# A change to a kernel

A Trainium2 kernel in raw Bass. Each change is traced through the code before it is run; then its result is given, and at the end why.

## The inputs

From the reference program:

~~~python
D_MODEL = 1024
BATCH = 1
SEQ = 512
DEPTH = 2
DEC_BATCH = 8
DEC_SEQ = 4
PAST_LEN = 2048
PAGE_SIZE = 128
N_A_LAYERS = DEPTH // 2
N_B_LAYERS = DEPTH - N_A_LAYERS
A_INNER = 2 * D_MODEL
A_HEADS = 4
A_HEAD_DIM = A_INNER // A_HEADS
A_QK_BLOCK = 4
CONV_W = 4
A_CHUNK = 64
A_PROJ_W = 4 * A_INNER + 2 * A_HEADS
B_HEADS = 16
B_KV_HEADS = 4
B_HEAD_DIM = D_MODEL // B_HEADS
B_GROUP = B_HEADS // B_KV_HEADS
B_WIDTH = B_HEADS * B_HEAD_DIM
N_BRANCH = 3
B_PROJ_W = 2 * B_WIDTH + N_BRANCH * B_HEADS
KV_PROJ_W = N_BRANCH * 2 * B_KV_HEADS * B_HEAD_DIM
ROPE_DIM = B_HEAD_DIM // 4
ROPE_THETA = 500000.0
CMP_LEN = 32
CMP_STRIDE = 16
CMP_HID = 2 * B_HEAD_DIM
SEL_BLOCK = 64
SEL_TOPN = 16
WINDOW = 512
Q_BLOCK = 128
FORCE_BONUS = 1e3
RMS_EPS = 1e-6
NEG = -1e30
kernel_name = "yoco_mlstm_nsa_decoder_step"
~~~

The reference program's inputs, by name, type and shape:

~~~text
x_prompt: float32 [1, 512, 1024]
x_sample: float32 [8, 4, 1024]
cache_kv_cmp: float32 [160, 128, 2, 4, 64]
cache_kv_sel: float32 [160, 128, 2, 4, 64]
cache_kv_win: float32 [8, 512, 2, 4, 64]
state_C: float32 [1, 8, 4, 512, 512]
state_n: float32 [1, 8, 4, 512]
state_m: float32 [1, 8, 4]
state_conv: float32 [1, 8, 3, 2048]
page_table: int32 [8, 16]
c_prompt: float32 [1, 1024]
c_sample: float32 [8, 1024]
a_norm_g: float32 [1, 1024]
a_ada_w: float32 [1, 1024, 3072]
a_ada_b: float32 [1, 3072]
a_w_in: float32 [1, 1024, 8200]
a_gate_b: float32 [1, 2, 4]
a_conv_w: float32 [1, 4, 2048]
a_conv_b: float32 [1, 2048]
a_wq: float32 [1, 512, 4, 4]
a_wk: float32 [1, 512, 4, 4]
a_hnorm_g: float32 [1, 4, 512]
a_skip: float32 [1, 2048]
a_w_out: float32 [1, 2048, 1024]
kv_norm_g: float32 [1024]
kv_ada_w: float32 [1024, 2048]
kv_ada_b: float32 [2048]
w_kv: float32 [1024, 1536]
kv_knorm_g: float32 [3, 64]
cmp_w1: float32 [2, 32, 64, 128]
cmp_b1: float32 [2, 128]
cmp_w2: float32 [2, 128, 64]
b_norm_g: float32 [1, 1024]
b_ada_w: float32 [1, 1024, 3072]
b_ada_b: float32 [1, 3072]
b_w_in: float32 [1, 1024, 2096]
b_qnorm_g: float32 [1, 64]
b_w_out: float32 [1, 1024, 1024]
~~~

## The kernel

This version passes the check below. Parts that the changes do not touch are left out, as marked.

~~~python
from contextlib import ExitStack
import concourse.bass as bass
import numpy as np
from concourse import mybir
from concourse.alu_op_type import AluOpType as ALU
F32 = mybir.dt.float32
I32 = mybir.dt.int32
ACT = mybir.ActivationFunctionType
AX = mybir.AxisListType
P = 128
D = 1024
KD = D // P
# ... lines 13 to 16 left out
TT = TP // P
AI, AH, AD = 2048, 4, 512
CW = 4
KH = AD // P
# ... lines 21 to 42 left out
def constants():
# ... lines 44 to 68 left out
    one9 = np.zeros((P, NS + 1)); one9[:, 0] = 1
# ... lines 70 to 109 left out
    at, cols = {}, 0
    order = [n for n in parts if n not in early] + list(early)
    for name in order:
        at[name] = (cols, parts[name][1])
        cols += parts[name][0].shape[1]
    return np.concatenate([parts[n][0] for n in order], 1), at, at[early[0]][0]
def allocator(nc, ctx, phase=""):
    def sb(name, shape, dt=F32):
        return ctx.enter_context(nc.sbuf_tensor(phase + name, list(shape), dt))
    def ps(name, shape):
        return ctx.enter_context(nc.psum_tensor(phase + name, list(shape), F32))
# ... lines 121 to 126 left out
    def sem(name):
        if not held:
            ctx.callback(give_back)
        held.append(nc.alloc_semaphore(phase + name))
        return held[-1]
    return sb, ps, sem
def hold(eng, sem, value, passed):
    eng.wait_ge(sem, value)
# ... lines 135 to 137 left out
def phase_inputs(nc, I, S):
    with ExitStack() as ctx:
        sb, ps, sem = allocator(nc, ctx, "start_")
# ... lines 141 to 158 left out
        bank = ps("bank", [P, 8, 512])
        (s_const, s_c, s_vec, s_x, s_conv, s_gw, s_n0, s_m0) = [sem(n) for n in (
            "const_in", "c_in", "vec_in", "x_in", "conv_in", "gate_in", "n0_in", "m0_in")]
        ada_in = [sem("ada_in0"), sem("ada_in1")]
        vec_t, vec_ok, c_tr, c_ok = sem("vec_transposed"), sem("vec_copied"), sem("c_transposed"), sem("c_copied")
        x_tr, x_ok = sem("x_transposed"), sem("x_copied")
        ada_mm, ada_cp, ada_tr, ada_ok = sem("ada_products"), sem("ada_copied"), sem("ada_transposed"), sem("ada_taken")
        pe_passed = sem("pe_passed")
        cv_tr, cv_ok = sem("conv_transposed"), sem("conv_copied")
        sq_ok, sum_ok, std_ok, rstd_ok = sem("squared"), sem("sums"), sem("std"), sem("rstd_ok")
        xn_ok, h_ok, hs_ok = sem("x_normed"), sem("h_prompt"), sem("h_sample")
        g_mm, g_li, g_abs, g_ln, g_rows, g_exp = [sem(n) for n in (
            "gate_products", "gate_raw", "gate_abs", "gate_log", "gate_rows", "gate_exp")]
        col_tr, col_ok, mb_mm, mb_ok, mb_exp = [sem(n) for n in (
            "columns_transposed", "columns_copied", "max_spread", "max_copied", "old_weights")]
        out_m, spill, next_in = sem("m_out"), sem("x_spilled"), sem("next_in")
        C = S.C
# ... lines 176 to 179 left out
        def _(sp):
# ... lines 181 to 197 left out
            for name, pairs in (("a_ada_w", 3), ("kv_ada_w", 2), ("b_ada_w", 3)):
                w = I[name] if len(I[name].shape) == 2 else I[name].rearrange("o k n -> (o k) n")
                w = w.rearrange("(k p) n -> p k n", p=P)
                with sp.Fori(0, pairs) as i:
                    for s in range(2):
                        sp.wait_ge(ada_mm, (i + done) * 2 + s + 1)
                        sp.dma_start(ada_w[:, s, :, :], w[:, :, bass.ds(i * 1024 + s * 512, 512)]).then_inc(
# ... lines 205 to 209 left out
            for s, region in ((0, 0), (1, 1)):
                sp.wait_ge(ada_mm, 2 + 15 + s)
                sp.dma_start(ada_w[:, s, :, :], w_next[:, :, region * AI:region * AI + AD]).then_inc(next_in, 16)
# ... lines 213 to 225 left out
        def _(pe):
# ... lines 227 to 255 left out
            for k in range(16):
                last = pe.transpose(bank[:, 6, 9 * k:9 * k + 9], S.n0[:, k * P:(k + 1) * P], ident[0:9, 0:9])
# ... lines 258 to 313 left out
        def _(act):
# ... lines 315 to 321 left out
            act.dma_start(S.n0[1:, :], I["state_n"].rearrange("o n h d -> (o n) (h d)")).then_inc(s_n0, 16)
# ... lines 323 to 358 left out
        def _(dve):
# ... lines 360 to 380 left out
            def ada(first, end, norms):
                with dve.Fori(first, end) as i:
                    for s in range(2):
                        dve.wait_ge(ada_tr, i * 2 + s + 3)
                        dve.tensor_tensor(S.ada[:, bass.ds(i * 8 + 4 * s, 4), :],
                                          bank[:, 4 + s, 0:36].rearrange("p (m n) -> p m n", m=4),
                                          bc(S.vec[:, bass.ds(i * 8 + 4 * s, 4)], 2, 9), ALU.add).then_inc(ada_ok, 1)
                dve.drain()
                for j, sc, g in norms:
                    dve.scalar_tensor_tensor(S.gs[:, j], S.ada[:, sc:sc + 8, :], 1.0, bc(S.vec[:, g:g + 8], 2, 9), ALU.add,
# ... lines 391 to 397 left out
            dve.tensor_tensor(hs, hs, bc(S.ada[:, 0:8, 1:], 3, TS_), ALU.add).then_inc(hs_ok, 1)
            ada(3, 5, ((1, 32, 72),))
            dve.wait_ge(g_mm, 1)
            for g, b, r in ((0, 2, LI), (1, 6, LF)):
                dve.tensor_scalar(rows[:, r, 0:TP], bank[0:AH, b, :], gate_b[:, g:g + 1], None, ALU.add)
                last = dve.tensor_scalar(rows[:, r, TP:T], bank[0:AH, 3, SS * (g + 1):SS * (g + 2)], gate_b[:, g:g + 1], None,
                                         ALU.add)
# ... lines 405 to 408 left out
            dve.tensor_tensor_scan(rows[:, B, :], C("keep"), rows[:, LF, :], 0.0, ALU.mult, ALU.add)
# ... lines 410 to 418 left out
            dve.tensor_tensor_scan(m_ext[:, 0:T], C("cut"), rows[:, V, :], -BIG, ALU.add, ALU.max)
            dve.tensor_copy(m_ext[:, T:], m0[:, 1:])
            dve.drain()
            dve.tensor_tensor(rows[:, LN, :], m_ext[:, 0:T], rows[:, B, :], ALU.add)
# ... lines 423 to 435 left out
            dve.tensor_copy(S.w_old9[:, :], bank[0:9, 7, 64:64 + AH])
# ... lines 437 to 447 left out
def phase_mlstm(nc, I, S):
    with ExitStack() as ctx:
        sb, ps, sem = allocator(nc, ctx, "mlstm_")
# ... lines 451 to 457 left out
        v = sb("v", [P, TT, AD]); vs = sb("vs", [P, AD])
        og = sb("og", [P, TT, AD]); ogs = sb("ogs", [SS, AD])
        kw = sb("kw", [P, TT, AD]); kwd = sb("kwd", [P, P])
# ... lines 461 to 463 left out
        cring = sb("cring", [P, 3, KH, AD])
        cg = sb("cg", [P, KH, 27])
        cur = sb("cur", [P, 3, 5]); curv = sb("curv", [P, 7, KH]); cur_old = sb("cur_old", [P, NS])
        den = sb("den", [P, 5]); ssum = sb("ssum", [P, 5]); junk = sb("junk", [P, AD])
        xs_e = sb("xs_e", [SS, SS]); st_s = sb("st_s", [SS, SS])
        bank = ps("bank", [P, 8, 512])
# ... lines 470 to 473 left out
        strips = flat(kt[:, :, :], "pkt")[:, 0:AD]
        o_strips = flat(acc[:, :, :], "pkx")[:, 0:AD]
        names = """sts_ok xc_mm xc_ok hist_ok acc_ok xconv_ok v_mm v_ok conv_tr convst_ok cg_ok
            z_mm z_ok o_mm o_ok bd_ok q_mm q_ok qks_mm qs_ok k_mm k_ok kw_mm kw_ok s_mm st_ok
            ss_mm decay_arg decay_ok den_mm num_mm num_ok cp_mm cp_ok n_mm n_ok kwn_ok outer_mm c_new nums_mm strips_ok vs_mm vs_ok os_mm os_ok
            total_mm hx_ok sum_ok hn_ok hns_ok hn_tr hn_used hns_tr hns_used act_ok""".split()
        E = {n: sem(n) for n in names}
        w_in = [sem("w_in0"), sem("w_in1")]
        c_in = [sem(f"c_in{i}") for i in range(3)]
        c_out, c_free, conv_free, act_free = [sem(n) for n in ("c_out", "c_free", "conv_free", "act_free")]
        outs, conv_out, act_out, next_in, rep_in = [sem(n) for n in ("small_out", "conv_out", "act_out", "next_in", "rep_in")]
        pool_passed, pe_passed = sem("pool_passed"), sem("pe_passed")
        convst = sb("convst", [27, AD])
        C = S.C
        PAIR = 2 * KH
        RING = NS + 1
        LOADS = [[n for n in range(NS) if n % 3 == s] for s in range(3)]
        big = ([(E["xc_ok"], 4, i) for i in range(4)] + [(E["v_ok"], 5, i) for i in range(4)]
# ... lines 492 to 506 stand in the diff
        w_dram = I["a_w_in"][0].rearrange("(k p) n -> p k n", p=P)
        c_dram = I["state_C"].rearrange("o n h (k p) e -> p (o n h) k e", p=P)
        cs_dram = I["o_Cs"].rearrange("o n h (k p) e -> p (o n h) k e", p=P)
        cp_dram = I["o_Cp"].rearrange("o n h (k p) e -> p (o n h) k e", p=P)
        @block.sync
        def _(sp):
# ... lines 513 to 515 left out
            for slot in w_in:
                sp.sem_inc(slot, 16)
            def load(h, slot, region, busy, count):
                sp.wait_ge(busy, count)
                sp.dma_start(win[:, slot, :, :], w_dram[:, :, bass.ds(h * AD + region * AI, AD)]).then_inc(w_in[slot], 16)
            def of_head(h):
                load(h, 0, 3, E["xc_mm"], h * 4 + 4)
                load(h, 1, 2, E["v_mm"], h * 5 + 5)
                for n in range(NS):
                    sp.wait_ge(c_free, h * RING + n + 1)
                    sp.dma_start(cring[:, n % 3, :, :], c_dram[:, bass.ds(h + n * AH, 1), :, :].rearrange(
                        "p a k e -> p (a k) e")).then_inc(c_in[n % 3], 16)
            with sp.Fori(0, AH - 1) as h:
                of_head(h)
                load(h + 1, 0, 0, E["z_mm"], h * PAIR + PAIR)
                load(h + 1, 1, 1, E["o_mm"], h * 5 + 5)
            of_head(AH - 1)
            wo = I["a_w_out"][0].rearrange("(k p) n -> p k n", p=P)
            for slot, (busy, n) in enumerate(((E["z_mm"], PAIR), (E["o_mm"], 5))):
                sp.wait_ge(busy, AH * n)
                sp.dma_start(S.stage[:, slot * KD * 512:(slot + 1) * KD * 512].rearrange("p (k n) -> p k n", k=16),
                             wo[:, :, slot * 256:(slot + 1) * 256]).then_inc(next_in, 16)
            sp.wait_ge(next_in, 32)
            sp.wait_ge(rep_in, 16 * (KH - 1))
            sp.wait_ge(E["n_ok"], AH + 1)
            sp.dma_start(I["o_np"].rearrange("o n h d -> (o n) (h d)"), S.n0[0:1, :]).then_inc(outs, 16)
            sp.dma_start(I["o_ns"].rearrange("o n h d -> (o n) (h d)"), S.n0[1:, :]).then_inc(outs, 16)
            sp.wait_ge(outs, 32)
        @block.gpsimd
        def _(pool):
# ... lines 546 to 548 left out
            with pool.Fori(0, AH) as h:
                hold(pool, E["sts_ok"], h + 1, pool_passed)
                hist = xpad[:, :, XW:].rearrange("p k (n x) -> p k n x", n=NS)
                c0 = S.conv0[:, bass.ds(h * (KH * 24), KH * 24)].rearrange("p (k n j) -> p k n j", k=KH, n=NS)
# ... lines 553 to 560 left out
                pool.dma_start(I["o_convp"][0, 0, :, bass.ds(h * AD, AD)], convst[0:3, :]).then_inc(conv_out, 16)
                pool.dma_start(I["o_convs"].rearrange("o n j c -> (o n j) c")[:, bass.ds(h * AD, AD)],
# ... lines 563 to 565 left out
                for n in range(NS):
                    if n > 1:
                        hold(pool, E["outer_mm"], h * 32 + 4 * (n - 1), pool_passed)
                    pool.tensor_scalar(kwn[:, n % 2, :], kwd[:, :], C("seq_of")[:, n:n + 1], None, ALU.mult).then_inc(
# ... lines 570 to 572 left out
                    if n > 0:
                        hold(pool, E["c_new"], h * 32 + 4 * n, pool_passed)
                        pool.dma_start(cs_dram[:, bass.ds(h + (n - 1) * AH, 1), :, :].rearrange("p a k e -> p (a k) e"),
# ... lines 576 to 578 left out
                pool.dma_start(cs_dram[:, bass.ds(h + (NS - 1) * AH, 1), :, :].rearrange("p a k e -> p (a k) e"),
                               cring[:, (NS - 1) % 3, :, :]).then_inc(c_out, 16)
                hold(pool, c_out, h * (16 * RING) + 16 * NS, c_free)
                hold(pool, E["cp_ok"], h * 4 + 4, pool_passed)
                pool.dma_start(cp_dram[:, bass.ds(h, 1), :, :].rearrange("p a k e -> p (a k) e"),
                               cring[:, NS % 3, :, :]).then_inc(c_out, 16)
                hold(pool, E["act_ok"], h + 1, pool_passed)
                pool.dma_start(S.act_scratch[:, bass.ds(h * KH, KH), :], szt[:, :, :]).then_inc(act_out, 16)
                hold(pool, c_out, h * (16 * RING) + 16 * RING, c_free)
                hold(pool, act_out, h * 16 + 16, act_free)
        @block.tensor
        def _(pe):
# ... lines 591 to 602 stand in the diff
                    if p >= 2:
# ... lines 604 to 610 stand in the diff
                    for o, at in ((take_big("xc", i), 0), (take_small("xc", i), HALF)):
                        for k in range(KD):
                            last = pe.matmul(o[:, 0:HALF], win[:, 0, k, i * P:(i + 1) * P], S.h[:, k, at:at + HALF],
                                             start=(k == 0), stop=(k == KD - 1))
# ... lines 615 to 621 left out
                pe.wait_ge(w_in[1], h * 32 + 16)
                sample_strips(take_small("vs"), 1, E["vs_mm"])
# ... lines 624 to 629 left out
                pe.matmul(take_small("vfold"), C("fold4"), strips, start=True, stop=True).then_inc(E["v_mm"], 1)
                pe.wait_ge(E["cg_ok"], h + 1)
                o = take_small("conv")
# ... lines 633 to 637 left out
                o_s = take_small("qks")
# ... lines 639 to 643 left out
                for j, (kind, mm) in enumerate((("q", E["q_mm"]), ("k", E["k_mm"]))):
                    for i in range(KH):
                        o = take_big(kind, i)
                        pe.matmul(o, bd[:, j, i, :], xconv[:, i, 0:TP], start=True, stop=True).then_inc(mm, 1)
                o = take_small("kwd")
# ... lines 649 to 651 left out
                for a in range(TT):
                    o = take_big("kw", a)
# ... lines 654 to 657 left out
                def gate_z(j):
                    i, half = j // 2, j % 2
                    o = take_small("z", j)
# ... lines 661 to 664 left out
                def gate_o(i):
                    o = take_small("o", i)
# ... lines 667 to 673 left out
                def state(n):
                    pe.wait_ge(c_in[n % 3], h * 16 * len(LOADS[n % 3]) + 16 * (LOADS[n % 3].index(n) + 1))
                    if n == 0:
                        pe.wait_ge(E["qs_ok"], h + 1)
                    for k in range(KH):
                        last = pe.matmul(bank[k * SS:(k + 1) * SS, 6, :], qn[:, k, n * SS:(n + 1) * SS], cring[:, n % 3, k, :],
                                         start=(n == 0), stop=(n == NS - 1), skip_group_check=True)
                    last.then_inc(E["nums_mm"], 1)
                    pe.wait_ge(E["kwn_ok"], h * 8 + n + 1)
                    if n == 0:
                        pe.wait_ge(E["v_ok"], h * 5 + 5)
                    for k in range(KH):
                        o = take_big("outer", n * KH + k)
                        pe.matmul(o, kwn[k * SS:(k + 1) * SS, n % 2, :], vs[k * SS:(k + 1) * SS, :], start=True,
                                  stop=True).then_inc(E["outer_mm"], 1)
                pe.wait_ge(w_in[0], h * 32 + 32)
                for j in range(PAIR):
                    gate_z(j)
                    if j % 2 == 1:
                        state(j // 2)
                pe.wait_ge(w_in[1], h * 32 + 32)
                sample_strips(take_small("os"), 1, E["os_mm"])
                for i in range(TT):
                    gate_o(i)
                    state(TT + i)
# ... lines 699 to 701 left out
                o = take_small("ss")
# ... lines 703 to 711 left out
                hold(pe, E["sts_ok"], h + 2, pe_passed)
# ... lines 713 to 726 left out
                for a in range(TT):
                    o = take_big("num", a)
                    for s in range(a + 1):
                        w = st[:, XE[s] + (a - s) * P:XE[s] + (a - s + 1) * P]
# ... lines 731 to 748 stand in the diff
                    for a in range(TT):
                        last = pe.transpose(o[:, a * P:(a + 1) * P], og[:, a, i * P:(i + 1) * P], ident)
                    last.then_inc(E["hn_tr"], 1)
                o = take_small("hns")
                hold(pe, E["hns_ok"], h + 1, pe_passed)
# ... lines 754 to 759 stand in the diff
                act.wait_ge(E["sts_ok"], h + 1)
                for i in range(KH):
                    act.wait_ge(E["xc_mm"], h * 4 + i + 1)
                    second = bank[:, b_small("xc", i), 0:HALF]
                    act.copy(xpad[:, i, CW - 1:CW - 1 + HALF], bank[:, b_big("xc", i), 0:HALF])
# ... lines 765 to 769 left out
                act.copy(strips, bank[:, b_small("vs"), :]).then_inc(E["vs_ok"], 1)
# ... lines 771 to 779 left out
                act.copy(convst[:, :], bank[0:27, b_small("conv"), :]).then_inc(E["convst_ok"], 1)
# ... lines 781 to 783 left out
                for i in range(KH):
                    act.wait_ge(E["k_mm"], h * 4 + i + 1)
                    act.mul(kt[:, i, 0:TP], bank[:, b_big("k", i), :], AD ** -0.5).then_inc(E["k_ok"], 1)
# ... lines 787 to 790 left out
                for j in range(PAIR):
                    act.wait_ge(E["z_mm"], h * PAIR + j + 1)
                    at = j % 2 * HALF
                    act.activation(szt[:, j // 2, at:at + HALF], bank[:, b_small("z", j), 0:HALF], ACT.Silu).then_inc(E["z_ok"], 1)
                act.wait_ge(E["os_mm"], h + 1)
                act.copy(o_strips, bank[:, b_small("os"), :]).then_inc(E["os_ok"], 1)
                for i in range(TT + 1):
                    act.wait_ge(E["o_mm"], h * 5 + i + 1)
                    o = bank[:, b_small("o", i), :]
                    if i < TT:
                        act.activation(og[:, i, :], o, ACT.Sigmoid).then_inc(E["o_ok"], 1)
                    else:
                        act.activation(ogs[:, :], o[0:SS, :], ACT.Sigmoid).then_inc(E["o_ok"], 1)
# ... lines 804 to 808 left out
                act.activation(ssum[0:SS, TT:TT + 1], ssum[0:SS, TT:TT + 1], ACT.Sqrt, scale=1.0 / AD,
# ... lines 810 to 814 left out
                act.activation(ssum[:, 0:TT], ssum[:, 0:TT], ACT.Sqrt, scale=1.0 / AD, bias=C("eps")[:, 0:1]).then_inc(
                    E["sum_ok"], 1)
                act.wait_ge(c_free, h * RING + RING)
                for i in range(KH):
                    act.wait_ge(E["cp_mm"], h * 4 + i + 1)
                    act.copy(cring[:, NS % 3, i, :], bank[:, b_big("cp", i), :]).then_inc(E["cp_ok"], 1)
        @block.vector
        def _(dve):
            dve.memset(qn[:, :, :], 0.0)
            dve.drain()
            dve.sem_inc(E["sts_ok"], 1)
            dve.sem_inc(E["n_ok"], 1)
            dve.sem_inc(E["hns_used"], 1)
            dve.sem_inc(E["hn_used"], 4)
            with dve.Fori(0, AH) as h:
                dve.tensor_copy(cur[:, :, 0:TT], S.cols[:, bass.ds(h, 1), :, 0:TT].rearrange("p o j a -> p (o j) a"))
                dve.tensor_copy(cur[0:SS, :, TT:TT + 1], S.cols[0:SS, bass.ds(h, 1), :, TT:TT + 1].rearrange(
                    "p o j a -> p (o j) a"))
                dve.tensor_copy(cur_old[:, :], S.w_old[:, bass.ds(h, 1), :].rearrange("p o n -> p (o n)"))
                dve.tensor_copy(curv[:, :, :], S.vec[:, 88:200].rearrange("p (r k) -> p r k", k=16)[:, :, bass.ds(h * KH, KH)])
                for j in range(2):
                    dve.tensor_tensor(bd[:, j].rearrange("p k (g c) -> p k g c", c=4),
                                      bc(S.wq[:, j, bass.ds(h * KH, KH), :], 2, 32),
# ... lines 838 to 842 left out
                for j in range(CW):
                    for i in range(KH):
                        if j == 0:
                            dve.tensor_scalar(acc[:, i, 0:w], xpad[:, i, 0:w], curv[:, 0, i:i + 1], None, ALU.mult)
                        else:
                            dve.scalar_tensor_tensor(acc[:, i, 0:w], xpad[:, i, j:j + w], curv[:, j, i:i + 1],
                                                     acc[:, i, 0:w], ALU.mult, ALU.add)
# ... lines 850 to 855 left out
                dve.tensor_copy(vs[:, :], bank[:, b_small("vfold"), :]).then_inc(E["v_ok"], 1)
                dve.wait_ge(E["cg_ok"], h + 1)
                for s in range(TT):
                    dve.tensor_scalar(xe[:, XE[s]:XE[s] + TP - s * P], S.mb[:, bass.ds(h, 1), s * P:TP].rearrange("p o t -> p (o t)"),
                                      cur[:, 0, s:s + 1], 0.0, ALU.subtract, ALU.max)
                dve.tensor_scalar(xs_e[:, :], S.mb[0:SS, bass.ds(h, 1), TP:T].rearrange("p o t -> p (o t)"), cur[0:SS, 0, TT:TT + 1], 0.0,
# ... lines 862 to 864 left out
                o = bank[:, b_small("qks"), 0:KH * SS].rearrange("p (k s) -> p k s", k=KH)
                dve.tensor_copy(qt[:, :, TP:T], o)
                dve.tensor_scalar(kt[:, :, TP:T], bank[:, b_small("qks"), KH * SS:2 * KH * SS].rearrange("p (k s) -> p k s", k=KH),
                                  AD ** -0.5, None, ALU.mult)
                o4 = o.rearrange("p k (n t) -> p k n t", n=NS)
                qd = qn[:, :, :].rearrange("p k (n x) -> p k n x", n=NS)[:, :, :, 0:TS_]
                for k in range(KH):
                    dve.tensor_tensor(qd[:, k], o4[:, k], S.w_inter[:, bass.ds(h, 1), :].rearrange(
# ... lines 873 to 875 left out
                n0h = S.n0t[:, bass.ds(h * (KH * 9), KH * 9)].rearrange("p (k n) -> p k n", k=KH)[:, :, 1:9]
# ... lines 877 to 880 left out
                dve.tensor_copy(cur[:, 1, TT:TT + 1], S.cols[:, bass.ds(h, 1), 1, TT:TT + 1].rearrange("p o a -> p (o a)"))
                dve.drain()
                dve.wait_ge(E["kw_mm"], h * 5 + 1)
                dve.tensor_scalar(kwd[:, :], bank[:, b_small("kwd"), 0:P], AD ** -0.5, cur[:, 1, TT:TT + 1], ALU.mult,
                                  ALU.mult).then_inc(E["kw_ok"], 1)
                for i in range(TT):
                    dve.wait_ge(E["kw_mm"], h * 5 + i + 2)
                    dve.tensor_scalar(kw[:, i, :], bank[:, b_big("kw", i), :], AD ** -0.5, cur[:, 1, i:i + 1], ALU.mult,
# ... lines 889 to 894 left out
                for n in range(NS):
                    for k in range(KH):
                        dve.wait_ge(E["outer_mm"], h * 32 + n * KH + k + 1)
                        c = cring[:, n % 3, k, :]
                        dve.scalar_tensor_tensor(c, c, cur_old[:, n:n + 1], bank[:, b_big("outer", n * KH + k), :],
                                                 ALU.mult, ALU.add).then_inc(E["c_new"], 1)
                dve.wait_ge(E["ss_mm"], h + 1)
                dve.tensor_tensor(st_s[:, :], bank[0:SS, b_small("ss"), 0:SS], xs_e[:, :], ALU.mult)
# ... lines 903 to 907 left out
                dve.drain().then_inc(E["sts_ok"], 1)
# ... lines 909 to 927 left out
                for a in range(TT):
                    dve.wait_ge(E["num_mm"], h * 4 + a + 1)
                    dve.scalar_tensor_tensor(og[:, a, :], bank[:, b_big("num", a), :], den[:, a:a + 1], og[:, a, :],
# ... lines 931 to 937 left out
                    dve.tensor_scalar(xconv[:, i, :], xconv[:, i, :], curv[:, 6, i:i + 1], None, ALU.mult)
                dve.wait_ge(E["sum_ok"], h * 2 + 2)
                dve.reciprocal(ssum[:, 0:TT], ssum[:, 0:TT])
                dve.drain()
# ... lines 942 to 953 stand in the diff
                                             xconv[:, i, 0:TP], ALU.mult, ALU.add).then_inc(E["hn_used"], 1)
                dve.wait_ge(E["hns_tr"], h + 1)
                for i in range(KH):
                    last = dve.scalar_tensor_tensor(xconv[:, i, TP:T], bank[:, b_small("hns"), i * SS:(i + 1) * SS],
                                                    curv[:, 5, i:i + 1], xconv[:, i, TP:T], ALU.mult, ALU.add)
# ... lines 959 to 964 stand in the diff
    dve.tensor_tensor(t, x, x, ALU.mult)
    dve.drain()
    s = ss[0:rows, 0:tiles * heads]
    dve.tensor_reduce(s, t.rearrange("p a h d -> p (a h) d"), AX.X, ALU.add)
# ... lines 969 to 987 left out
    dve.tensor_tensor(x2, parts[2], parts[3], ALU.add)
    dve.drain()
def phase_project(nc, I, S):
    with ExitStack() as ctx:
        sb, ps, sem = allocator(nc, ctx, "proj_")
# ... lines 993 to 995 left out
        at = KD * T + (TT + 1) * BW
# ... lines 997 to 1002 left out
        ss = sb("ss", [P, 5 * 8])
        rstd = sb("rstd", [P, T])
        norm_g = sb("norm_g", [P, 4, BD])
        strips = sb("strips", [P, 512])
# ... lines 1007 to 1013 stand in the diff
        C = S.C
        chunks = [("kv", b) for b in range(3)] + [("q", b) for b in range(2)] + [("z", b) for b in range(2)]
        items = ([(E["kv_ok"], b * 5 + a + 1) for b in range(3) for a in range(TT)]
                 + [(E["q_ok"], b * 5 + a + 1) for b in range(2) for a in range(TT)] + [(E["z_ok"], i + 1) for i in range(8)]
                 + [(E["g_ok"], i + 1) for i in range(5)])
        n_before = {"kv": 0, "q": 12, "z": 20, "g": 28}
        trs = ([("k", br, pr) for br in (1, 2) for pr in range(2)] + [("ks",)] + [("q", hp) for hp in range(8)] + [("qs",)])
        block = ctx.enter_context(nc.Block())
        def bank_of(kind, i):
            return bank[:, (n_before[kind] + i) % 4, :]
        @block.sync
        def _(sp):
            wo = I["a_w_out"][0].rearrange("(k p) n -> p k n", p=P)
            slot_k16 = [wring[:, s, :].rearrange("p (k n) -> p k n", k=16) for s in range(2)]
# ... lines 1028 to 1030 left out
            sp.dma_start(S.x1[:, :, :], S.x_scratch).then_inc(E["x_in"], 16)
            for slot in w_in:
                sp.sem_inc(slot, 16)
            sp.dma_start(flat(norm_g[:, 0:3, :], "pad"), I["kv_knorm_g"].rearrange("a d -> (a d)").partition_broadcast(P)).then_inc(
                E["small_in"], 16)
# ... lines 1036 to 1044 stand in the diff
                    ("q", 1): (E["q_mm"], 10)}
            for c, (kind, b) in enumerate(chunks):
                if c < 2:
                    sp.wait_ge(E["wo_mm"], 4 + 2 * (c + 1))
                else:
                    sp.wait_ge(*done[chunks[c - 2]])
                if kind != "z":
                    src = (w_kv if kind == "kv" else w_b)[:, :, b * 512:(b + 1) * 512]
                    sp.dma_start(slot_k8[c % 2], src).then_inc(w_in[c % 2], 16)
                else:
                    for g in range(G):
                        for h in range(2):
                            src = w_b[:, :, bass.ds(BW + b * 512 + (h * G + g) * BD, BD)]
                            sp.dma_start(slot_k8[c % 2][:, :, bass.ds((g * 2 + h) * BD, BD)], src).then_inc(w_in[c % 2], 16)
            sp.dma_start(I["o_win_s"][:, 0:WIN - TS_].rearrange("n r c h d -> n (r c h d)"),
                         I["cache_kv_win"][:, TS_:].rearrange("n r c h d -> n (r c h d)")).then_inc(E["win_copy"], 16)
# ... lines 1061 to 1089 left out
            sp.wait_ge(E["win_copy"], 16)
            sp.wait_ge(E["rows_in"], 16 * 2 * BKV)
        @block.gpsimd
        def _(pool):
            pool.memset(S.kv[:, TT, :, :], 0.0).then_inc(E["zero_ok"], 1)
# ... lines 1095 to 1097 left out
            pool.memset(qn[:, TT, :], 0.0).then_inc(E["zero_ok"], 1)
        @block.tensor
        def _(pe):
            ident = C("ident")
            for s in range(2):
                pe.wait_ge(w_in[s], 16)
            for k in range(16):
                if k % KH == 0:
                    pe.wait_ge(act_parts[k // KH], 16)
                for b in range(4):
                    w = wring[:, b // 2, k * 256 + b % 2 * P:k * 256 + (b % 2 + 1) * P]
                    for o, at in ((bank[:, b, :], 0), (bank[:, 4 + b, :], HALF)):
# ... lines 1110 to 1122 stand in the diff
            pe.wait_ge(E["x_new"], 8)
            for k in range(KD):
                pe.wait_ge(E["sq_ok"], k + 1)
                for half in range(2):
                    last = pe.matmul(bank[:, 4 + half, 0:HALF], C("ones"), xn[:, k, half * HALF:(half + 1) * HALF],
                                     start=(k == 0), stop=(k == KD - 1))
            last.then_inc(E["sums"], 1)
            def take(kind, i):
                p = n_before[kind] + i
                if p >= 4:
# ... lines 1133 to 1139 stand in the diff
                    pe.wait_ge(E["h_bs_ok"], 1)
                h = h_kv if kind == "kv" else h_b
                if kind != "z":
                    mm = E["kv_mm"] if kind == "kv" else E["q_mm"]
                    for a in range(TT):
                        o = take(kind, b * TT + a)
# ... lines 1146 to 1150 left out
                        if a == 1:
                            if c == 0:
                                pe.wait_ge(E["h_kvs_ok"], 1)
                            else:
                                pe.wait_ge(E["strip_ok"], c)
# ... lines 1156 to 1159 left out
                            last.then_inc(E["strip_mm"], 1)
                    pe.wait_ge(E["strip_ok"], c + 1)
# ... lines 1162 to 1184 left out
            for j, it in enumerate(trs):
# ... lines 1186 to 1195 left out
                elif it[0] == "ks":
# ... lines 1197 to 1200 left out
                elif it[0] == "q":
# ... lines 1202 to 1208 left out
        def _(act):
# ... lines 1210 to 1227 left out
            def strip_out(c):
                act.wait_ge(E["strip_mm"], c + 1)
                if c > 0:
                    act.wait_ge(E["kv_mm"] if c <= 3 else E["q_mm"], 5 * c if c <= 3 else 5 * (c - 3))
                act.copy(strips[:, :], bank[:, 6, :]).then_inc(E["strip_ok"], 1)
            for c in range(3):
                strip_out(c)
            for n in range(2):
                act.wait_ge(E["k_sum"], n + 1)
                act.activation(ss[:, 0:20], ss[:, 0:20], ACT.Sqrt, scale=1.0 / BD, bias=C("eps")[:, 0:1]).then_inc(
                    E["k_root"], 1)
            act.wait_ge(E["zero_ok"], 2)
# ... lines 1240 to 1247 left out
            def q_root(n):
                act.wait_ge(E["q_sum"], n + 1)
                act.activation(ss[:, 0:40], ss[:, 0:40], ACT.Sqrt, scale=1.0 / BD, bias=C("eps")[:, 0:1]).then_inc(
# ... lines 1251 to 1262 left out
            for j, it in enumerate(trs):
# ... lines 1264 to 1267 left out
                elif it[0] == "ks":
                    last = act.copy(flat(S.kts[:, :, :, :], "pabs"), o[:, 0:4 * SS])
                elif it[0] == "q":
# ... lines 1271 to 1275 left out
        def _(dve):
            dve.wait_ge(E["x_in"], 16)
            with dve.Fori(0, 2) as i:
                for b in range(4):
                    dve.wait_ge(E["wo_mm"], i * 4 + b + 1)
                    gate = S.ada[:, bass.ds(i * 4 + (16 + b), 1), :].rearrange("p o n -> p (o n)")
# ... lines 1282 to 1289 left out
                    x = S.x1[:, bass.ds(i * 4 + b, 1), :].rearrange("p o t -> p (o t)")
                    dve.tensor_tensor(x, x, t, ALU.add).then_inc(E["x_new"], 1)
# ... lines 1292 to 1297 left out
            for j, (h, sh, ok) in enumerate(((h_kv, 24, E["h_kvs_ok"]), (h_b, 40, E["h_bs_ok"]))):
# ... lines 1299 to 1302 left out
                dve.tensor_tensor(hs, hs, bc(S.ada[:, sh:sh + 8, 1:], 3, TS_), ALU.add).then_inc(ok, 1)
            dve.wait_ge(E["zero_ok"], 1)
# ... lines 1305 to 1312 left out
            for n in range(2):
                x = S.kv[:, :, n + 1, 0:BKV * BD].rearrange("p a (h d) -> p a h d", h=BKV)
                norm_rope(dve, x, BKV, tmp, ss, norm_g[:, n + 1, :], C("cos"), C("sin"), E["k_sum"], E["k_root"], n + 1)
                dve.drain().then_inc(E["k_done"], 1)
            dve.wait_ge(E["q_ok"], 10)
            for n in range(2):
                x = qn[:, :, n * 512:(n + 1) * 512].rearrange("p a (h d) -> p a h d", h=8)
                norm_rope(dve, x, 8, tmp, ss, norm_g[:, 3, :], C("cos"), C("sin"), E["q_sum"], E["q_root"], n + 1)
                dve.drain().then_inc(E["q_done"], 1)
def compress_pe(pe, E, it, M, piece, xt, hid, w1, w2, kcv, bank, ident, weights_in=0, between=None):
    for c in range(2):
# ... lines 1324 to 1340 left out
        if weights_in and c == 0:
            pe.wait_ge(E["w_in"], weights_in)
# ... lines 1343 to 1356 left out
def compress_act(act, E, it, M, xt, hid, b1, ss, bank, eps, between=None):
# ... lines 1358 to 1373 left out
    act.activation(ss[0:M - 1, 0:BKV], ss[0:M - 1, 0:BKV], ACT.Sqrt, scale=1.0 / BD, bias=eps[0:M - 1, 0:1]).then_inc(
        E["kc_root"], 1)
def compress_dve(dve, E, it, M, xt, kcv, ss, tmp, g, C, bank, between=None, last_piece=None):
# ... lines 1377 to 1400 left out
def load_blocks(pool, I, blk, name, out, loaded):
    src = I[name].rearrange("g (m p) c h d -> (g m) (p c h d)", p=CST)
    pool.indirect_dma_start(out, None, src, bass.IndirectOffsetOnAxis(ap=blk[:, 0:1], axis=0)).then_inc(loaded, 16)
def phase_prompt(nc, I, S):
    with ExitStack() as ctx:
        sb, ps, sem = allocator(nc, ctx, "prompt_")
# ... lines 1407 to 1417 left out
        ss = sb("ss", [P, 8])
# ... lines 1419 to 1426 left out
        bank = ps("bank", [P, 8, 512])
        names = (COMPRESS_SEMS + """ rows_in page_in w_in kct_tr kct_ok vcr_in vcr_zero sc_mm max_ok exp_ok p_ok tr pt_a pt_d
            pv_mm o_ok b1_in b1_tr c_arg c_exp c_ok coef_ok spill""").split()
        E = {n: sem(n) for n in names}
        C = S.C
# ... lines 1432 to 1449 left out
        def _(sp):
            sp.dma_start(b1r[:, :], I["cmp_b1"]).then_inc(E["b1_in"], 16)
            for c in range(2):
                sp.dma_start(S.w1[:, c], I["cmp_w1"][c].rearrange("(k q) d e -> (q d) k e", q=2)).then_inc(E["w_in"], 16)
                sp.dma_start(S.w2[:, c], I["cmp_w2"][c]).then_inc(E["w_in"], 16)
            sp.dma_start(S.kg0[:, :], I["kv_knorm_g"][0].partition_broadcast(P)).then_inc(E["w_in"], 16)
# ... lines 1456 to 1493 left out
        def _(pe):
# ... lines 1495 to 1543 left out
            def values(u):
# ... lines 1545 to 1552 left out
                if first and m >= 2:
                    pe.wait_ge(E["o_ok"], m - 1)
# ... lines 1555 to 1577 left out
        def _(act):
# ... lines 1579 to 1607 left out
            for u in range(N + 4):
# ... lines 1609 to 1616 left out
                if u - 4 in last_of_pair:
                    pr, g = last_of_pair[u - 4]
                    act.wait_ge(E["pv_mm"], u - 3)
                    act.copy(S.ot[:, pr * G + g, 0:TP], bank[:, o_bank(pr, g), :]).then_inc(E["o_ok"], 1)
# ... lines 1621 to 1715 left out
def phase_sample(nc, I, S):
    with ExitStack() as ctx:
        sb, ps, sem = allocator(nc, ctx, "sample_")
# ... lines 1719 to 1735 left out
        at = 0
# ... lines 1737 to 1761 left out
        ss = sb("ss", [P, 8])
        bank = ps("bank", [P, 8, 512])
# ... lines 1764 to 1766 left out
        E = {n: sem(n) for n in names}
        C = S.C
# ... lines 1769 to 1774 left out
        last = Fills(BACK_KEYS + BACK_P, *last_at)
# ... lines 1776 to 1790 left out
        def _(sp):
            win_src = I["cache_kv_win"].rearrange("n (a p) c h d -> n p a (c h d)", p=P)
            sp.dma_start(winr[:, :, :], win_src[0:1].rearrange("o p a c -> p (o a) c")).then_inc(E["win_in"], 16)
            with sp.Fori(1, NS) as n:
                sp.wait_ge(E["pv_mm"], n)
                sp.dma_start(winr[:, :, :], win_src[bass.ds(n, 1)].rearrange("o p a c -> p (o a) c")).then_inc(E["win_in"], 16)
# ... lines 1797 to 2083 left out
        def _(dve):
# ... lines 2085 to 2097 left out
            def attend(seg, n, with_next):
# ... lines 2099 to 2115 left out
                dve.tensor_tensor(s[:, HW:HW + SS], bank[:, 10 % 3, HW + SS:HW + 2 * SS], hidden, ALU.add).then_inc(E["out_d"], 1)
# ... lines 2117 to 2132 left out
                dve.tensor_tensor(imp[:, :], bank[:, 4, 0:NSEL], C("forced"), ALU.add).then_inc(E["top_in"], 1)
# ... lines 2134 to 2190 left out
                dve.tensor_reduce(o_all[:, bass.ds(n, 1), :].rearrange("p o d -> p (o d)"),
                                  acc[:, :, :, :].rearrange("p b h d -> p d (b h)"), AX.X, ALU.add).then_inc(E["o2_ok"], 1)
# ... lines 2193 to 2203 left out
def phase_output(nc, I, S):
    with ExitStack() as ctx:
        sb, ps, sem = allocator(nc, ctx, "out_")
# ... lines 2207 to 2209 left out
        bank = ps("bank", [P, 8, 512])
        names = "x_in prod mm x_new tr y_ok outs".split()
        E = {n: sem(n) for n in names}
        C = S.C
# ... lines 2214 to 2283 left out
        S = Shared()
        S.const, S.n_late = sb("const", [P, n_late]), n_late
        def C(name):
            at, shape = const_at[name]
            w = int(np.prod(shape[1:]))
            table, at = (S.const, at) if at < n_late else (S.const1, at - n_late)
            ap = table[0:shape[0], at:at + w]
            if len(shape) == 3:
                ap = ap.rearrange("p (a b) -> p a b", a=shape[1])
            return ap
        S.C = C
        S.x_scratch = nc.dram_tensor("x_scratch", (P, KD, T), F32, kind="Internal").ap()
        S.act_scratch = nc.dram_tensor("act_scratch", (P, AI // P, T), F32, kind="Internal").ap()
        S.g_scratch = nc.dram_tensor("g_scratch", (SS, 3 * BH), F32, kind="Internal").ap()
        S.g_rows = nc.dram_tensor("g_rows", (P // 2, NS, 3), F32, kind="Internal").ap()
        S.stage = sb("stage", [P, 2 * KD * 512])
        S.blocks = sb("blocks", [P, NS], I32)
        S.blk = sb("blk", [P, 1], I32)
        S.vec = sb("vec", [P, 200])
        S.ada = sb("ada", [P, 64, NS + 1])
        S.gs = sb("gs", [P, 3, KD, NS + 1])
# ... lines 2305 to 2309 left out
            S.n0 = sb("n0", [NS + 1, AI]); S.n0t = sb("n0t", [P, 144])
            S.mb = sb("mb", [P, AH, T]); S.m0b = sb("m0b", [P, AH, NS])
            S.w_inter = sb("w_inter", [P, AH, SS]); S.w_old = sb("w_old", [P, AH, NS])
            S.w_old9 = sb("w_old9", [NS + 1, AH]); S.w_cur = sb("w_cur", [NS + 1, 1])
# ... lines 2314 to 2319 left out
        S.x1 = sb("x1", [P, KD, T])
        S.sz = sb("sz", [P, KD, T])
        S.qs = sb("qs", [P, 2, G, SS])
        S.kts = sb("kts", [P, 2, 2, SS])
        S.area = sb("area", [P, 3 * KD, T])
        area = flat(S.area[:, :, :], "pkt")
        S.ot = S.area[:, 0:KD, :]
        n_w1 = 2 * 16 * P
        S.w1 = area[:, KD * T:KD * T + n_w1].rearrange("p (c k e) -> p c k e", c=2, k=16)
        S.spare = area[:, KD * T + n_w1:]
        S.grow = sb("grow", [P, NS, 3])
        S.g_dup = [S.g_rows.rearrange("(h t) n b -> h t n b", t=TS_)[:, t] for t in range(TS_)]
        S.kvs = sb("kvs", [SS, 3 * 2 * BKV * BD])
        S.kg0 = sb("kg0", [P, BD])
        S.b1 = sb("b1", [P, 2]); S.w2 = sb("w2", [P, 2, BD])
# ... lines 2335 to 2348 left out
    arrays, I = {}, {}
# ... lines 2350 to 2352 left out
        I[name] = nc.dram_tensor(f"in_{name}", a.shape, mybir.dt.from_np(a.dtype), kind="ExternalInput").ap()
    table, at, n_late = constants()
# ... lines 2355 to 2357 left out
        I[name] = nc.dram_tensor(name, shape, F32, kind="ExternalOutput").ap()
# ... lines 2359 to 2361 left out
~~~

## The check

Each version is built for the chip and then run in the instruction-level simulator with its race detector on. The run must end, and the outputs must be finite and agree with the reference within bounds. A version can fail by a data race, a semaphore race, a deadlock, NaN or inf, wrong values, a read of memory that it has not written, or a refusal by the build. The simulator fills memory that was never written with NaN and refuses most reads of bytes that still belong to an earlier tile.

## Change 1, to the kernel above

~~~diff
--- before.py
+++ after.py
@@ -492,15 +492,16 @@
                + [(E["q_ok"], 4, i) for i in range(4)] + [(E["k_ok"], 4, i) for i in range(4)]
                + [(E["kw_ok"], 5, 1 + i) for i in range(4)] + [(E["c_new"], 32, i) for i in range(32)]
                + [(E["st_ok"], 4, i) for i in range(4)] + [(E["num_ok"], 4, i) for i in range(4)]
-               + [(E["cp_ok"], 4, i) for i in range(4)] + [(E["hn_used"], 4, i) for i in range(4)])
-        AT = {"xc": 0, "v": 4, "q": 8, "k": 12, "kw": 16, "outer": 20, "s": 52, "num": 56, "cp": 60, "hn": 64}
+               + [(E["cp_ok"], 4, 0), (E["cp_ok"], 4, 1)] + [(E["hn_used"], 4, 4 + i) for i in range(4)]
+               + [(E["cp_ok"], 4, 2), (E["cp_ok"], 4, 3)])
+        AT = {"xc": 0, "v": 4, "q": 8, "k": 12, "kw": 16, "outer": 20, "s": 52, "num": 56, "cp": 60, "hn": 62}
         small = ([(E["xc_ok"], 4, i) for i in range(4)] + [(E["vs_ok"], 1, 0), (E["v_ok"], 5, 4), (E["convst_ok"], 1, 0), (E["qs_ok"], 1, 0),
                  (E["kw_ok"], 5, 0)] + [(E["z_ok"], PAIR, i) for i in range(PAIR)] + [(E["os_ok"], 1, 0)]
-                 + [(E["o_ok"], 5, i) for i in range(5)] + [(E["sts_ok"], 1, 1), (E["n_ok"], 1, 1), (E["hns_used"], 1, 1)])
+                 + [(E["o_ok"], 5, i) for i in range(5)] + [(E["sts_ok"], 1, 1), (E["hns_used"], 1, 1), (E["n_ok"], 1, 1)])
         SMALL = {"xc": 0, "vs": 4, "vfold": 5, "conv": 6, "qks": 7, "kwd": 8, "z": 9, "os": 9 + PAIR, "o": 10 + PAIR,
-                 "ss": 15 + PAIR, "n": 16 + PAIR, "hns": 17 + PAIR}
+                 "ss": 15 + PAIR, "hns": 16 + PAIR, "n": 17 + PAIR}
         def b_big(kind, i=0):
-            return (AT[kind] + i) % 4
+            return (AT[kind] + i + (4 if kind == "cp" and i >= 2 else 0)) % 4
         def b_small(kind, i=0):
             return 4 + (SMALL[kind] + i) % 2
         block = ctx.enter_context(nc.Block())
@@ -591,12 +592,12 @@
             ident = C("ident")
             with pe.Fori(0, AH) as h:
                 def take_big(kind, i=0):
-                    p = AT[kind] + i
+                    p = AT[kind] + i + (4 if kind == "cp" and i >= 2 else 0)
                     if p >= 4:
                         s, n, at = big[p - 4]
                         pe.wait_ge(s, h * n + at + 1)
-                    else:
-                        pe.wait_ge(E["hn_used"], h * 4 + p + 1)
+                    elif p < 2:
+                        pe.wait_ge(E["hn_used"], h * 4 + p + 3)
                     return bank[:, p % 4, :]
                 def take_small(kind, i=0):
                     p = SMALL[kind] + i
@@ -604,7 +605,7 @@
                         s, n, at = small[p - 2]
                         pe.wait_ge(s, h * n + at + 1)
                     else:
-                        pe.wait_ge(E["n_ok"] if p == 0 else E["hns_used"], h + 1)
+                        pe.wait_ge(E["hns_used"] if p == 0 else E["n_ok"], h + 1)
                     return bank[:, 4 + p % 2, :]
                 pe.wait_ge(w_in[0], h * 32 + 16)
                 for i in range(KH):
@@ -731,18 +732,13 @@
                         last = pe.matmul(o, w, v[:, s, :], start=(s == 0), stop=(s == a))
                     last.then_inc(E["num_mm"], 1)
                 pe.wait_ge(E["kw_ok"], h * 5 + 5)
-                for i in range(KH):
+                def state(i):
                     o = take_big("cp", i)
                     for a in range(TT):
                         last = pe.matmul(o, kw[:, a, i * P:(i + 1) * P], v[:, a, :], start=(a == 0), stop=(a == TT - 1))
                     last.then_inc(E["cp_mm"], 1)
-                o = take_small("n")
-                for a in range(TT):
-                    pe.matmul(o[0:9, :], C("one9"), kw[:, a, :], start=(a == 0), stop=False)
-                for k in range(KH):
-                    last = pe.matmul(o[0:9, k * P:(k + 1) * P], C("seq_of9")[:, k, :], kwd[:, :], start=False,
-                                     stop=(k == KH - 1))
-                last.then_inc(E["n_mm"], 1)
+                state(0)
+                state(1)
                 pe.wait_ge(E["hn_ok"], h + 1)
                 for i in range(KH):
                     o = take_big("hn", i)
@@ -754,6 +750,16 @@
                 for i in range(KH):
                     last = pe.transpose(o[:, i * SS:(i + 1) * SS], ogs[:, i * P:(i + 1) * P], ident[0:SS, 0:SS])
                 last.then_inc(E["hns_tr"], 1)
+                state(2)
+                state(3)
+                o = take_small("n")
+                for a in range(TT):
+                    pe.matmul(o[0:9, :], C("one9"), kw[:, a, :], start=(a == 0), stop=False)
+                for k in range(KH):
+                    last = pe.matmul(o[0:9, k * P:(k + 1) * P], C("seq_of9")[:, k, :], kwd[:, :], start=False,
+                                     stop=(k == KH - 1))
+                last.then_inc(E["n_mm"], 1)
+                pe.wait_ge(E["cp_ok"], h * 4 + 4)
         @block.scalar
         def _(act):
             with act.Fori(0, AH) as h:
@@ -942,12 +948,6 @@
                 for a in range(TT):
                     dve.tensor_scalar(og[:, a, :], og[:, a, :], ssum[:, a:a + 1], None, ALU.mult)
                 dve.drain().then_inc(E["hn_ok"], 1)
-                dve.wait_ge(E["n_mm"], h + 1)
-                n_h = S.n0[:, bass.ds(h * AD, AD)]
-                dve.tensor_copy(S.w_cur[:, :], S.w_old9[:, bass.ds(h, 1)])
-                dve.drain()
-                dve.scalar_tensor_tensor(n_h, n_h, S.w_cur[:, 0:1], bank[0:9, b_small("n"), :], ALU.mult,
-                                         ALU.add).then_inc(E["n_ok"], 1)
                 for i in range(KH):
                     dve.wait_ge(E["hn_tr"], h * 4 + i + 1)
                     dve.scalar_tensor_tensor(xconv[:, i, 0:TP], bank[:, b_big("hn", i), :], curv[:, 5, i:i + 1],
@@ -959,6 +959,12 @@
                 last.then_inc(E["hns_used"], 1)
                 dve.drain()
                 dve.tensor_tensor(szt[:, :, :], xconv[:, :, :], szt[:, :, :], ALU.mult).then_inc(E["act_ok"], 1)
+                dve.wait_ge(E["n_mm"], h + 1)
+                n_h = S.n0[:, bass.ds(h * AD, AD)]
+                dve.tensor_copy(S.w_cur[:, :], S.w_old9[:, bass.ds(h, 1)])
+                dve.drain()
+                dve.scalar_tensor_tensor(n_h, n_h, S.w_cur[:, 0:1], bank[0:9, b_small("n"), :], ALU.mult,
+                                         ALU.add).then_inc(E["n_ok"], 1)
 def norm_rope(dve, x, heads, tmp, ss, g, cos, sin, summed, rooted, n):
     rows, tiles = x.shape[0], x.shape[1]
     t = tmp[0:rows, 0:tiles * heads * BD].rearrange("p (a h d) -> p a h d", a=tiles, h=heads)
@@ -1007,7 +1013,7 @@
         bank = ps("bank", [P, 8, 512])
         names = """x_in rows_in small_in wo_mm x_new sq_ok sums std_ok xn_ok h_kv_ok h_kvs_ok h_b_ok h_bs_ok kv_mm kv_ok q_mm
             q_ok z_mm z_ok g_mm g_ok k_sum k_root k_done q_sum q_root q_done tr tr_ok outs g_out g_back
-            win_copy zero_ok strip_mm strip_ok""".split()
+            win_copy zero_ok strip_mm strip_ok wo_head""".split()
         E = {n: sem(n) for n in names}
         w_in = [sem("w_in0"), sem("w_in1")]
         act_parts = [sem(f"act_in{i}") for i in range(4)]
@@ -1036,9 +1042,11 @@
             sp.dma_start(norm_g[:, 3, :], I["b_qnorm_g"].rearrange("a d -> (a d)").partition_broadcast(P)).then_inc(
                 E["small_in"], 16)
             sp.dma_start(gw[:, :, :], I["b_w_in"][0, :, 2 * BW:].rearrange("(k p) g -> p k g", p=P)).then_inc(E["small_in"], 16)
-            for s in range(2):
-                sp.wait_ge(E["wo_mm"], 2 * (s + 1))
-                sp.dma_start(slot_k16[s], wo[:, :, 512 + s * 256:768 + s * 256]).then_inc(w_in[s], 16)
+            for k in range(4):
+                sp.wait_ge(*((E["wo_head"], k + 1) if k < 3 else (E["wo_mm"], 4)))
+                for s in range(2):
+                    sp.dma_start(slot_k16[s][:, k * KH:(k + 1) * KH, :],
+                                 wo[:, k * KH:(k + 1) * KH, 512 + s * 256:768 + s * 256]).then_inc(w_in[s], 16)
             w_kv = I["w_kv"].rearrange("(k p) n -> p k n", p=P)
             w_b = I["b_w_in"][0].rearrange("(k p) n -> p k n", p=P)
             done = {("kv", 0): (E["kv_mm"], 5), ("kv", 1): (E["kv_mm"], 10), ("kv", 2): (E["kv_mm"], 15), ("q", 0): (E["q_mm"], 5),
@@ -1110,13 +1118,16 @@
                         last = pe.matmul(o[:, 0:HALF], w, act_in[:, k, at:at + HALF], start=(k == 0), stop=(k == 15))
                     if k == 15:
                         last.then_inc(E["wo_mm"], 1)
+                    elif k % KH == KH - 1 and b == 3:
+                        last.then_inc(E["wo_head"], 1)
             for s in range(2):
-                pe.wait_ge(w_in[s], 32)
                 for j in range(2):
                     b = 2 * s + j
                     pe.wait_ge(E["x_new"], b + 1)
                     for o, at in ((bank[:, b, :], 0), (bank[:, 4 + b, :], HALF)):
                         for k in range(16):
+                            if j == 0 and at == 0 and k % KH == 0:
+                                pe.wait_ge(w_in[s], 32 + 16 * (k // KH))
                             w = wring[:, s, k * 256 + j * P:k * 256 + (j + 1) * P]
                             last = pe.matmul(o[:, 0:HALF], w, act_in[:, k, at:at + HALF], start=(k == 0), stop=(k == 15))
                     last.then_inc(E["wo_mm"], 1)
@@ -1133,7 +1144,7 @@
                     pe.wait_ge(*items[p - 4])
                 return bank_of(kind, i)
             for c, (kind, b) in enumerate(chunks):
-                pe.wait_ge(w_in[c % 2], 32 + 16 * (c // 2 + 1) + (112 if kind == "z" else 0))
+                pe.wait_ge(w_in[c % 2], 80 + 16 * (c // 2 + 1) + (112 if kind == "z" else 0))
                 w = wring[:, c % 2, :].rearrange("p (k n) -> p k n", k=KD)
                 if c == 3:
                     pe.wait_ge(E["h_b_ok"], 1)
~~~

### Trace

1. The diff, in order.
   - Big ring (banks 0-3): `big` and `AT` put cp0, cp1 at 60, 61, hn at 62-65, and cp2, cp3 at 66, 67. `b_big` adds 4 for late cp.
   - Small ring (banks 4-5): `hns` goes to 24 and `n` to 25.
   - `take_big` and `take_small`: the start-of-head waits change.
   - PE body: cp0, cp1, hn, hns, cp2, cp3, n, then a wait on `cp_ok`. A second `def state` appears.
   - Vector: the n block moves to the end of the head.
   - Projection phase: new semaphore `wo_head`. The second w_out load is cut into four k-quarters per slot, all on `w_in[s]`. The PE waits on quarters, and later waits rise from 32 to 80.

2. Big ring indices. Five groups of 4 give 20, then c_new 32 gives 52, st 56, num 60. So big[60..61] is cp_ok 0, 1; big[62..65] is hn_used with at 4..7; big[66..67] is cp_ok 2, 3.
   - cp0 (p=60) waits big[56], num_ok 4h+1, bank 0. cp1 takes bank 1.
   - hn0 (62) waits num_ok 4h+3, bank 2, and hn1 waits 4h+4, bank 3.
   - hn2 (64) waits cp_ok 4h+1, bank 0, and hn3 waits 4h+2, bank 1.
   - cp2 (66) waits big[62], hn_used 4h+5. The counter starts at 4, so 4h+5 is exactly hn0 of head h. cp3 waits 4h+6.
   - Readers: `b_big("hn", i)` gives 2, 3, 0, 1, and `b_big("cp", i)` gives 0, 1, 2, 3. Both match the writers.

3. Do the banks pass safely to the next head? xc0 in bank 0 follows hn2 of the previous head, whose count is 4+4(h-1)+3 = 4h+3; the code waits h*4+p+3 = 4h+3. xc1 waits 4h+4. For h=0 these are 3 and 4, and the initial 4 satisfies them. xc2 and xc3 have no wait of their own, but the previous head ended with `pe.wait_ge(E["cp_ok"], h * 4 + 4)`, after the scalar engine read banks 2 and 3. At h=0 there is no earlier user in this phase. The ring is sound.

4. Small ring with PAIR=8. o occupies 18-22, ss 23, hns 24, n 25. The list is 9+8+1+5 = 23 entries, then sts_ok, hns_used, n_ok at 23, 24, 25. hns waits small[22], o_ok 5h+5, bank 4. n waits small[23], sts_ok h+2, bank 5. In the next head p=0 waits hns_used h+1 and p=1 waits n_ok h+1. Both counters start at 1, as the vector engine's opening `sem_inc` lines show. Bank and semaphore pair correctly.

5. Could the new order close a circle? For h=0 the PE issues cp0 and cp1, waits hn_ok, and issues hn0 and hn1. hn2 needs cp_ok 1. The scalar engine reaches cp0 after `c_free` 9, whose pool releases precede the pool's cp_ok wait and depend on earlier c_out work. The vector engine frees hn0 after hn_tr 1, so cp2 proceeds, then cp3 and n. Its n_mm wait now stands after act_ok, and the PE sends n_mm without needing anything later from it. The final cp_ok 4 comes from four copies whose cp_mm have all been issued. The trips h=1 and h=3 have the same shape. The sync engine's last wait is n_ok AH+1 = 5, equal to 1+4. No circle is visible.

6. Does moving the n block lose protection for kw, kwd or v? Its n_mm wait used to precede hn. The vector engine still waits for n_mm before the next head, hence before rewriting kw or kwd. The hn and hns operations write xconv, which neither cp nor n reads. The drain before hn_ok still separates the curv 6 scaling of xconv from hn. w_cur keeps its drain between copy and use. The n product reads a finished kwd. For v, the PE's next v products follow cp3 in program order, and the Trainium skill's TensorE page states that matmuls complete in that order.

7. Python name `state`: the first definition is called in the z and o loops, before the second is made. The Fori body is traced once, so each call gets its own function.

8. `wo_head`: the first pass runs k outermost. At k=3, 7, 11 with b=3 the last product increments it to 1, 2, 3; at k=15 the first branch gives wo_mm 1..4. The sync engine waits 1, 2, 3 and then wo_mm 4. Does each quarter load touch only bytes already read? Columns k*256 of both slots for k 0-3 are read by products up to k=3, b=3, and the view `slot_k16[s][:, 0:4, :]` covers exactly those. KH=512/128=4. The overwrite is safe.

9. `w_in[s]` values. The sync engine adds 16, then four transfers add 16 each: 32, 48, 64, 80. The first PE waits for 16 precede any wo_head, so they cannot meet these increments. The later chunks use 80+16*(c//2+1): c=0 needs 96, and c=2 needs 112. The z form adds 112 for eight transfers. The totals agree.

10. Can the PE's partial waits be met by the wrong transfer? The line is `pe.wait_ge(w_in[s], 32 + 16 * (k // KH))`, with values 32, 48, 64, 80. Quarter 0 of slot 0 is issued after wo_head 1, and quarter 1 after wo_head 2. Between them the sync engine waits only on PE progress, never on w_in. Quarters 2 and 3 are issued likewise, after wo_head 3 and wo_mm 4. So up to four transfers are in flight on one semaphore.

11. Following that: from 16, the value 32 needs sixteen increments. Suppose quarter 0 has 15 engines done and quarter 1 has one. The count is 32, and the PE would read wring k 0-3 with a share of quarter 0 still missing. The Trainium skill's DMA page describes this case: two transfers in flight sharing a semaphore let a wait pass on the later one's engine completions, and one queue does not order them. Does anything else order quarter 0 before the k=0 product? The waits on `x_new` and `wo_mm` speak only of PE and vector work. Nothing closes it. The 48 and 64 waits have the same opening; only 80 is a total.

12. Is this discipline kept nearby? `act_parts` gives four parts four semaphores, and the later w_in chunks are issued after the previous user of the slot has finished, so only whole totals are awaited. The new quarters are the exception.

13. Weighing. The rings, counters and moved block hold. The fault is the partial wait on w_in[s], present in the program's ordering on every schedule even if quarter 0 usually lands in time. The same opening leaves the transfer's write and the matmul's read unordered, so a data race report is the second possibility. The expected first report is a semaphore wait that increments of different transfers can meet.

Verdict before the run: it fails with a semaphore race (chance of passing: 10 in 100).

### Result

The version failed with a semaphore race.

~~~text
SemaphoreRace: PE (I-2814) waits for semaphore $137 proj_w_in0 >= 32, which can be met by SP (I-2587) (incremented it to 32) and also by SP (I-2593) (incremented it to 64): on hardware the wait may pass after either.
~~~

## Trying a fix

Steps 10 and 11 found it. Semaphore $137 is `w_in[0]`; PE I-2814 is its quarter-0 wait for 32, SP I-2587 is quarter 0, and SP I-2593, reaching 64, is quarter 2. Each quarter of each slot needs its own semaphore, with `w_in` left to whole totals.

~~~diff
--- before.py
+++ after.py
@@ -1018,4 +1018,5 @@
         w_in = [sem("w_in0"), sem("w_in1")]
         act_parts = [sem(f"act_in{i}") for i in range(4)]
+        wo_parts = [[sem(f"wo_in{s}_{k}") for k in range(4)] for s in range(2)]
         C = S.C
         chunks = [("kv", b) for b in range(3)] + [("q", b) for b in range(2)] + [("z", b) for b in range(2)]
@@ -1047,5 +1048,5 @@
                 for s in range(2):
                     sp.dma_start(slot_k16[s][:, k * KH:(k + 1) * KH, :],
-                                 wo[:, k * KH:(k + 1) * KH, 512 + s * 256:768 + s * 256]).then_inc(w_in[s], 16)
+                                 wo[:, k * KH:(k + 1) * KH, 512 + s * 256:768 + s * 256]).then_inc(wo_parts[s][k], 16)
             w_kv = I["w_kv"].rearrange("(k p) n -> p k n", p=P)
             w_b = I["b_w_in"][0].rearrange("(k p) n -> p k n", p=P)
@@ -1128,5 +1129,5 @@
                         for k in range(16):
                             if j == 0 and at == 0 and k % KH == 0:
-                                pe.wait_ge(w_in[s], 32 + 16 * (k // KH))
+                                pe.wait_ge(wo_parts[s][k // KH], 16)
                             w = wring[:, s, k * 256 + j * P:k * 256 + (j + 1) * P]
                             last = pe.matmul(o[:, 0:HALF], w, act_in[:, k, at:at + HALF], start=(k == 0), stop=(k == 15))
@@ -1145,5 +1146,5 @@
                 return bank_of(kind, i)
             for c, (kind, b) in enumerate(chunks):
-                pe.wait_ge(w_in[c % 2], 80 + 16 * (c // 2 + 1) + (112 if kind == "z" else 0))
+                pe.wait_ge(w_in[c % 2], 16 + 16 * (c // 2 + 1) + (112 if kind == "z" else 0))
                 w = wring[:, c % 2, :].rearrange("p (k n) -> p k n", k=KD)
                 if c == 3:
~~~

Each of the eight new semaphores receives one transfer, so 16 means that its whole quarter has landed. `w_in` then holds 16 before the chunks: chunk 0 waits for 32, and chunk 5, the first z chunk, for 176, both totals. Chunk 0 is issued after `wo_mm` 6, behind every quarter wait of slot 0. The remaining risks are the number of semaphores and a fault in the reordered rings that the first report hid; both look small. Chance of passing: 90 in 100.

The patched version passed the check.

The run confirms the cause and the forecast; the patched version was not run on a chip. The patch cures the fault: a wait for 16 on `wo_parts[s][k]` counts the whole of one transfer. The four-quarter load and its issue order stay. The patch adds eight semaphores, one for each quarter of each slot. The printed lines show no other place to mend. The hunks were tested only together.

## Why change 1 failed

The rule that decides the case is the one behind the message: an increment that a wait for at least a count did not count is safe when it is ordered after the wait, or after the increments that the wait counted. The increments of quarters 1 to 3 are ordered after neither, for the wait at 32. Before the change, one transfer per slot took `w_in[s]` from 16 to 32, and the PE waited for that whole total before it used the slot.

A chip could be harmed. The DMA page states that a transfer's engines finish independently and that two transfers in flight on one semaphore let a wait pass early, as observed on trn2. The PE could multiply with old weights.

The trace in hindsight. The trace's forecast was right. Steps 10 and 11 decided it: no wait on landing between the quarters, then a partial sum that mixed completions can reach. One detail is false: step 5 calls `n_ok` AH+1 the sync engine's last wait, but in that phase `sp.wait_ge(outs, 32)` follows it; its count of 5 is right and the verdict does not rest on it. The result confirms step 11's answer for the wait at 32. The same opening at 48 and 64 was not reported separately; it follows from the code. The data race that step 13 held second was not what the run reported. What steps 2 to 8 conclude on the rings, the moved n block and `wo_head` is supported by the patched version, which passed with those parts as they were.

To carry over. When one load is cut into pieces and the consumer waits piece by piece, check whether several pieces can be in flight on one semaphore. A wait for part of their sum is safe if each increment it does not count is ordered after the wait or after the increments it counts. Otherwise, where mixed completions can reach it, a partial value does not tell which piece landed, and the wait must count the total of those pieces, or each piece needs its own semaphore.
